# A change to a kernel

A Trainium2 kernel in Tile. Each change is traced through the code before it is run; then its result is given, and at the end why.

## The inputs

From the reference program:

~~~python
D_MODEL = 1024
BATCH = 1
SEQ = 1024
DEPTH = 1
NSA_HEADS = 8
NSA_KV_GROUPS = 2
NSA_HEAD_DIM = 64
CMP_BLOCK = 32
CMP_STRIDE = 16
CMP_HIDDEN = 128
SEL_BLOCK = 64
SEL_TOPK = 8
WINDOW = 512
Q_BLOCK = 128
GLA_HEADS = 4
GLA_DK = 64
GLA_DV = 128
GLA_CHUNK = 64
GLA_LOWRANK = 16
GLA_TAU = 16.0
D_FF = 2816
EPS = 1e-6
NEG_INF = -1e30
FORCE = 1e9
NSA_Q_W = NSA_HEADS * NSA_HEAD_DIM
NSA_KV_W = NSA_KV_GROUPS * NSA_HEAD_DIM
GLA_K_W = GLA_HEADS * GLA_DK
GLA_V_W = GLA_HEADS * GLA_DV
D_MIX = NSA_Q_W + GLA_V_W
IN_SPLITS = (NSA_Q_W, NSA_KV_W, NSA_KV_W, NSA_KV_W, NSA_KV_W, NSA_KV_W, NSA_KV_W, NSA_HEADS * 3, GLA_K_W, GLA_K_W, GLA_V_W, GLA_V_W, GLA_LOWRANK)
D_IN_PROJ = sum(IN_SPLITS)
kernel_name = 'nsa_gla_macaron_hybrid'
_drawn_inputs = setup_inputs
def setup_inputs(seed: int = 0) -> dict:
    key = jax.random.key(seed)
    ks = jax.random.split(key, 24)
    f32 = jnp.float32
    def nrm(k, shape, scale):
        return jax.random.normal(k, shape, f32) * scale
    def gain(k, n):
        return 1.0 + 0.02 * jax.random.normal(k, (DEPTH, n), f32)
    L = DEPTH
    return {
        'x': nrm(ks[0], (BATCH, SEQ, D_MODEL), 1.0),
        'ffn1_norm': gain(ks[1], D_MODEL),
        'ffn1_w_gate': nrm(ks[2], (L, D_MODEL, D_FF), D_MODEL ** -0.5),
        'ffn1_w_up': nrm(ks[3], (L, D_MODEL, D_FF), D_MODEL ** -0.5),
        'ffn1_w_down': nrm(ks[4], (L, D_FF, D_MODEL), D_FF ** -0.5),
        'mix_norm': gain(ks[5], D_MODEL),
        'w_in': nrm(ks[6], (L, D_MODEL, D_IN_PROJ), D_MODEL ** -0.5),
        'nsa_pe_k': nrm(ks[7], (L, CMP_BLOCK, NSA_HEAD_DIM), 0.02),
        'nsa_w1_k': nrm(ks[8], (L, CMP_BLOCK * NSA_HEAD_DIM, CMP_HIDDEN), (CMP_BLOCK * NSA_HEAD_DIM) ** -0.5),
        'nsa_w2_k': nrm(ks[9], (L, CMP_HIDDEN, NSA_HEAD_DIM), CMP_HIDDEN ** -0.5),
        'nsa_pe_v': nrm(ks[10], (L, CMP_BLOCK, NSA_HEAD_DIM), 0.02),
        'nsa_w1_v': nrm(ks[11], (L, CMP_BLOCK * NSA_HEAD_DIM, CMP_HIDDEN), (CMP_BLOCK * NSA_HEAD_DIM) ** -0.5),
        'nsa_w2_v': nrm(ks[12], (L, CMP_HIDDEN, NSA_HEAD_DIM), CMP_HIDDEN ** -0.5),
        'gla_w_a2': nrm(ks[13], (L, GLA_LOWRANK, GLA_K_W), GLA_LOWRANK ** -0.5),
        'gla_b_a': nrm(ks[14], (L, GLA_K_W), 0.1),
        'gla_norm': gain(ks[15], GLA_DV),
        'w_out': nrm(ks[16], (L, D_MIX, D_MODEL), D_MIX ** -0.5),
        'ffn2_norm': gain(ks[17], D_MODEL),
        'ffn2_w_gate': nrm(ks[18], (L, D_MODEL, D_FF), D_MODEL ** -0.5),
        'ffn2_w_up': nrm(ks[19], (L, D_MODEL, D_FF), D_MODEL ** -0.5),
        'ffn2_w_down': nrm(ks[20], (L, D_FF, D_MODEL), D_FF ** -0.5),
        'final_norm': 1.0 + 0.02 * jax.random.normal(ks[21], (D_MODEL,), f32),
    }
def setup_inputs(seed=0):
    import zlib
    import numpy as np
    out = dict(_drawn_inputs(seed))
    spreads = {}
    factors = {'ffn1_norm': 5.148,
     'mix_norm': 3.223,
     'nsa_pe_k': 200.0,
     'nsa_pe_v': 200.0,
     'gla_b_a': 3.404,
     'gla_norm': 21.069,
     'ffn2_norm': 29.276,
     'final_norm': 20.714}
    for name, (base, spread) in spreads.items():
        noise = np.random.default_rng([zlib.crc32(name.encode()), seed]).standard_normal(out[name].shape)
        drawn = base * np.exp(spread * noise) if base else spread * noise
        out[name] = __import__('jax').numpy.asarray(drawn.astype(out[name].dtype))
    for name, factor in factors.items():
        out[name] = (out[name] * factor).astype(out[name].dtype)
    return out
~~~

## The kernel

This version passes the check below. Parts that the changes do not touch are left out, as marked.

~~~python
from contextlib import ExitStack
import concourse.bass as bass
import concourse.tile as tile
from concourse import mybir
F32 = mybir.dt.float32
R32 = mybir.dt.float32r
BF = mybir.dt.bfloat16
I32 = mybir.dt.int32
AF = mybir.ActivationFunctionType
OP = mybir.AluOpType
AX = mybir.AxisListType
PSUM = bass.MemoryType.PSUM
D = 1024
T = 1024
KT = 8
FT = 22
EPS = 1e-6
NEG = -1e30
class Layer:
    def __init__(self, ctx, tc, ins, out, dbg):
        self.ctx, self.tc, self.nc = ctx, tc, tc.nc
        self.ins, self.out, self.dbg = ins, out, dbg
        nc = self.nc
        pool = lambda name, bufs=1, **kw: ctx.enter_context(tc.tile_pool(name=name, bufs=bufs, **kw))
        self.const = pool("const")
        self.ident = self.const.tile([128, 128], F32, name="ident")
        self.ones = self.const.tile([128, 1], F32, name="ones")
        self.gains = self.const.tile([128, 4, KT], F32, name="gains")
        self.mhalf = self.const.tile([128, 4], F32, name="mhalf")
        self.small = pool("small", 2)
        self.nt = pool("nt", 2)
        self.raw = pool("raw", 3)
        self.ps = pool("ps", 1, space=PSUM)
# ... lines 34 to 39 left out
        for _ in range(n):
# ... lines 41 to 51 left out
    def drain(self):
        while self.side:
            self.tick()
    def later(self, n):
        self.owed += n
    def weight(self, i):
        while self.wnext <= i:
            self.owed -= 1
            self.fetch()
        if any(w is self.wtile[i] for w, _ in self.wrest):
            self.settle()
        return self.wtile[i]
    def load_consts(self):
        nc = self.nc
        nc.vector.memset(self.ones, 1.0)
        nc.vector.memset(self.mhalf, -0.5)
        nc.gpsimd.dma_start(self.ident, self.ins["c_ident"])
        nc.gpsimd.dma_start(self.gains, self.ins["gains"])
        self.cg = self.const.tile([128, 256], F32, name="cg")
        nc.gpsimd.dma_start(self.cg, self.ins["c_gla"])
        self.gn = self.const.tile([128, 128], F32, name="gn")
        nc.gpsimd.dma_start(self.gn, self.ins["gla_norm"].to_broadcast([128, 128]))
    def open_inner(self, h=[]):
        self.inner = self.inner or ExitStack()
        pool = lambda name, bufs: self.inner.enter_context(self.tc.tile_pool(name=name, bufs=bufs))
        self.ring = [pool(f"w{i}", 2) for i in range(3)]
        hp = pool("hp", 1)
        return h + [hp.tile([128, 2, KT, 512], R32, name=f"h{i}") for i in range(len(h), 2)]
    def open_half(self):
        self.inner = ExitStack()
        hp = self.inner.enter_context(self.tc.tile_pool(name="h0p", bufs=1))
        return [hp.tile([128, 2, KT, 512], R32, name="h0")]
    def close_inner(self):
        self.inner.close()
        self.inner = None
    def pair(self):
        return self.ps.tile([128, 2, 512], F32, name="pair", tag="s", bufs=2)
    def one_bank(self, i):
        return self.ps.tile([128, 512], F32, name="bank", tag=f"b{i}")
    def bank(self):
        self.nbank += 1
        return self.one_bank(self.nbank % 3)
    def split(self, hi, lo, src):
        self.nc.scalar.activation(hi, src, AF.Copy)
        self.nc.vector.tensor_tensor(lo, src, hi.bitcast(F32), OP.subtract)
    def mm3(self, ps, w, x, first, last):
        mm = self.nc.tensor.matmul
        mm(ps, w[0], x[0], start=first, stop=False, skip_group_check=True)
        mm(ps, w[0], x[1], start=False, stop=False, skip_group_check=True)
        mm(ps, w[1], x[0], start=False, stop=last, skip_group_check=True)
    def weights(self, srcs):
        self.wsrc, self.wraw, self.wtile, self.wrest, self.wnext = list(srcs), {}, {}, [], 0
    def raws(self, i):
        for j in range(i, min(i + 3, len(self.wsrc))):
            if j not in self.wraw:
                self.wraw[j] = self.raw.tile([128, 1024], F32, name="raw", tag="raw")
                self.nc.sync.dma_start(self.wraw[j], self.wsrc[j])
    def fetch(self, n=1):
        for _ in range(n):
            i = self.wnext
            if i >= len(self.wsrc):
                return
            self.raws(i)
            w = self.ring[i % 6 // 2].tile([128, 2, 1024], R32, name="w", tag="w")
            self.settle()
            self.nc.scalar.activation(w[:, 0], self.wraw[i], AF.Copy)
            self.wrest.append((w, self.wraw[i]))
            self.wtile[i] = w
            self.wnext += 1
    def settle(self):
        for w, raw in self.wrest:
            self.nc.vector.tensor_tensor(w[:, 1], raw, w[:, 0].bitcast(F32), OP.subtract)
        self.wrest = []
    def squares(self, st, x, half, k, eng):
        nc = self.nc
        ts = slice(half * 512, half * 512 + 512)
        n = st["n"] = st.get("n", 0) + 1
        sq = self.nt.tile([128, 512], F32, name="acc", bufs=1) if n == 1 else self.nt.tile([128, 512], F32, name="sq")
        nc.scalar.activation(sq, x[:, k, ts], AF.Square)
        st.setdefault("sums", []).append(sq)
        if n > 2:
            acc, prev, _ = st["sums"]
            eng.tensor_tensor(acc, acc, prev, OP.add)
            del st["sums"][1]
    def rms(self, st):
        nc = self.nc
        ss = self.one_bank(3)[:, :4]
        for i, sq in enumerate(st["sums"]):
            for tt in range(4):
                nc.tensor.matmul(ss[:, tt:tt + 1], sq[:, tt * 128:tt * 128 + 128], self.ones,
                                 start=(i == 0 and tt == 0), stop=(i == 1 and tt == 3), skip_group_check=True)
        yield
        v = self.small.tile([128, 4], F32, name="v")
        nc.vector.tensor_scalar(v, ss, 1.0 / D, EPS, op0=OP.mult, op1=OP.add)
        r = self.small.tile([128, 4], F32, name="r")
# ... lines 147 to 150 left out
        for tt in range(4):
            nc.tensor.matmul(st["rb"][:, tt * 128:tt * 128 + 128], r[:, tt:tt + 1].to_broadcast([128, 128]),
                             self.ident, start=(tt == 0), stop=(tt == 3), skip_group_check=True)
        yield
    def norm(self, st, x, h, which, half):
# ... lines 156 to 161 left out
        for k in range(KT + 1):
            if rest:
                rest[0].tensor_tensor(*rest[1:], OP.subtract)
            if k < KT:
                hf = self.nt.tile([128, 512], F32, name="hf")
                nc.vector.scalar_tensor_tensor(hf, x[:, k, ts], self.gains[:, which, k:k + 1], st["rb"],
                                               op0=OP.mult, op1=OP.mult)
                nc.scalar.activation(h[half][:, 0, k], hf, AF.Copy)
                rest = (nc.vector if k % 2 else nc.gpsimd, h[half][:, 1, k], hf, h[half][:, 0, k].bitcast(F32))
            yield
    def ffn(self, x, h, w, post):
        nc, tc = self.nc, self.tc
        with ExitStack() as ctx:
            tmp = ctx.enter_context(tc.tile_pool(name="tmp", bufs=2))
            ap = ctx.enter_context(tc.tile_pool(name="ap", bufs=2))
            NC = FT // 2
            def gidx(c, j):
                return w + (4 * c if c < 2 else 6 * c - 2) + 2 * j
            def didx(c, j):
                return w + (6 * c + 8 if c < NC - 1 else 6 * NC - 2) + j
            def act(c, j, half, a):
                p = self.pair()
                t = tmp.tile([128, 512], F32, name="t")
# ... lines 185 to 195 left out
                self.split(a[:, 0], a[:, 1], t)
            def down(c, a, half, last=False, last_chunk=False):
                ts = slice(half * 512, half * 512 + 512)
                for ot in range(KT):
                    if not last_chunk:
                        p = self.one_bank(ot % 4)
                    else:
                        p = self.pair()[:, 0] if ot % 2 else self.bank()
                    os_ = slice(ot * 128, ot * 128 + 128)
                    for j in range(2):
# ... lines 206 to 214 left out
            for c in range(NC):
                a = {(j, half): ap.tile([128, 2, 512], R32, name=f"a{j}{half}")
                     for j in range(2) for half in range(2)}
                order = [(0, 0), (0, 1), (1, 0), (1, 1)] if c else [(0, 0), (1, 0), (0, 1), (1, 1)]
                for j, half in order:
                    if c == 0 and half:
                        self.drain()
                    act(c, j, half, a[j, half])
# ... lines 223 to 237 left out
    def fm(self, i, cols, h, half):
        p, w = self.bank(), self.weight(i)
        for k in range(KT):
            ks = slice(k * 128, k * 128 + cols)
            self.mm3(p[:cols], (w[:, 0, ks], w[:, 1, ks]), (h[half][:, 0, k], h[half][:, 1, k]),
                     k == 0, k == KT - 1)
            if k % 2:
                self.tick()
        return p
    def tm(self, p, ws, n, h, i, ks=range(KT), first=True, last=True):
        half, ts = i // 4, slice(i % 4 * 128, i % 4 * 128 + 128)
        per = 1024 // n
        mm = self.nc.tensor.matmul
        for k in ks:
            w = self.weight(ws + k // per)
            c = slice(k % per * n, k % per * n + n)
            a, b = h[half][:, 0, k, ts], h[half][:, 1, k, ts]
            f, l = first and k == 0, last and k == KT - 1
            mm(p, a, w[:, 0, c], start=f, stop=False, skip_group_check=True)
            mm(p, a, w[:, 1, c], start=False, stop=False, skip_group_check=True)
            mm(p, b, w[:, 0, c], start=False, stop=l, skip_group_check=True)
            if k % 2:
                self.tick()
    def gates_and_decays(self, gsT, gates, la, wa):
        nc = self.nc
        pg = self.pair()[:, 0].rearrange("p (i c) -> p i c", i=8)
        for i in range(8):
            nc.tensor.transpose(pg[:, i], gsT[:, i * 128:i * 128 + 128], self.ident[:64, :64])
        nc.scalar.activation(gates, pg[:, :, 32:64], AF.Tanh, scale=0.5)
        nc.vector.tensor_scalar(gates, gates, 0.5, 0.5, op0=OP.mult, op1=OP.add)
        yield
        zs = []
        for j in range(4):
# ... lines 271 to 273 left out
            for i in range(2):
                c = (2 * j + i) * 128
                nc.tensor.matmul(z[:, i], gsT[:32, c:c + 128], wa, start=(i == 0), stop=(i == 1),
                                 skip_group_check=True)
            nc.scalar.activation(la[:, 2 * j:2 * j + 2], z, AF.Abs)
            zs.append(z)
# ... lines 280 to 288 left out
    def gla(self, h, qk, la, gv, wr, og_dram, one, work):
        nc, tc, ins = self.nc, self.tc, self.ins
        triu, amask, gn = self.cg[:, :128], self.cg[:, 128:].bitcast(I32), self.gn
        S = [one.tile([128, 2, 256], F32, name=f"S{i}") for i in range(2)]
        A_sb = [one.tile([128, 4, 128], F32, name=f"A{i}") for i in range(2)]
        qz = [one.tile([128, 2, 2, 128], F32, name=f"qz{i}") for i in range(2)]
        for t in S[:1] + A_sb + qz:
            nc.vector.memset(t, 0.0)
        def decay(i):
            ts = slice(i * 128, i * 128 + 128)
            st = D[i] = {"p": self.pair()}
            b = st["p"][:, 0, :256].rearrange("p (a t) -> p a t", a=2)
            for pr in range(2):
                nc.tensor.matmul(b[:, pr], la[:, i, pr * 128:pr * 128 + 128], triu,
                                 start=(pr == 0), stop=(pr == 1), skip_group_check=True)
            return b
        def decay2(i, b):
            ts = slice(i * 128, i * 128 + 128)
            eb = work.tile([128, 2, 128], F32, name="eb", bufs=3)
            nc.scalar.activation(eb, b, AF.Exp)
            ki = work.tile([128, 2, 128], F32, name="ki")
            nc.scalar.activation(ki, b, AF.Exp, scale=-1.0)
            bl = work.tile([128, 4, 1], F32, name="bl")
            b4 = b.rearrange("p a (c t) -> p (a c) t", c=2)
            nc.vector.tensor_copy(bl, b4[:, :, 63:64])
            es = work.tile([128, 4, 64], F32, name="es")
# ... lines 315 to 320 left out
        def decay3(i):
            ts = slice(i * 128, i * 128 + 128)
            for j in range(2):
                s = slice(j * 64, j * 64 + 64)
                nc.gpsimd.tensor_tensor(qz[i % 2][s, :, j], qk[s, 0:2, ts], D[i]["eb"][s], OP.mult)
        def scores(i, p):
            A = p[:, 1].rearrange("p (h t) -> p h t", h=4)
            for pr in range(2):
                nc.tensor.matmul(A[:, 2 * pr:2 * pr + 2], D[i]["ki"][:, pr], qz[i % 2][:, pr],
                                 start=True, stop=True)
            kp = p[:, 0, 256:].rearrange("p (a t) -> p a t", a=2)
            for pr in range(2):
                nc.tensor.transpose(kp[:, pr], D[i]["kst"][:, pr], self.ident)
            return A, kp
        def scores2(i, A, kp):
            am = A_sb[i % 2]
            nc.vector.copy_predicated(am, amask[:, None, :].to_broadcast([128, 4, 128]), A)
            kt = work.tile([128, 2, 128], F32, name="kt")
            nc.scalar.activation(kt, kp, AF.Copy)
            D[i].update(am=am, kt=kt)
        def update(kt, v):
            kv = self.pair().rearrange("p c (a v) -> p c a v", a=2)
            for c in range(2):
                cs = slice(c * 64, c * 64 + 64)
                for pr in range(2):
                    nc.tensor.matmul(kv[:, c, pr], kt[cs, pr], v[cs, pr * 256:pr * 256 + 256],
                                     start=True, stop=True)
            return kv
        def inter(i, c, o, eb, kv):
            cs = slice(c * 64, c * 64 + 64)
            if i or c:
                for hd in range(4):
                    nc.tensor.matmul(o[cs, hd], qz[i % 2][:, hd // 2, hd % 2, cs],
                                     S[c][:, hd // 2, hd % 2 * 128:hd % 2 * 128 + 128],
                                     start=False, stop=(c == 1 and hd == 3), skip_group_check=True)
            if i < 7 or c == 0:
                for pr in range(2):
                    nc.vector.scalar_tensor_tensor(S[1 - c][:, pr], S[c][:, pr],
                                                   eb[:, pr, c * 64 + 63:c * 64 + 64], kv[:, c, pr],
                                                   op0=OP.mult, op1=OP.add)
        def finish(i, o, sg):
            og = self.nt.tile([128, 512], F32, name="acc", bufs=1).rearrange("p (h t) -> p h t", h=4)
            nc.scalar.activation(og, o, AF.Square)
            ss = work.tile([128, 4], F32, name="ss")
            nc.vector.tensor_reduce(ss, og, AX.X, OP.add)
            nc.vector.tensor_scalar(ss, ss, 4.0 / 128, 4.0 * EPS, op0=OP.mult, op1=OP.add)
            nc.gpsimd.tensor_tensor(ss, ss, self.mhalf, OP.pow)
            og = self.nt.tile([128, 512], F32, name="sq").rearrange("p (h t) -> p h t", h=4)
            for hd in range(4):
                nc.vector.scalar_tensor_tensor(og[:, hd], o[:, hd], ss[:, hd:hd + 1], sg[:, hd],
                                               op0=OP.mult, op1=OP.mult)
            return og
        def out(i, og):
            pT = self.one_bank(3)
            for hd in range(4):
                nc.tensor.transpose(pT[:, hd * 128:hd * 128 + 128], og[:, hd], self.ident)
            ot = work.tile([128, 2, 512], R32, name="ot", bufs=1)
            self.split(ot[:, 0], ot[:, 1], pT)
            half, ts = i // 4, slice(i % 4 * 128, i % 4 * 128 + 128)
            for s in range(2):
                nc.sync.dma_start(og_dram[half][:, s, 4:8, ts],
                                  ot[:, s].bitcast(F32).rearrange("p (h t) -> p h t", h=4))
        def lead():
            for i in range(2):
                b = decay(i)
                decay2(i, b)
                yield
                decay3(i)
                yield
                yield
            p = self.pair()
            sc = scores(0, p)
            scores2(0, *sc)
            yield
# ... lines 395 to 397 left out
        for i in range(8):
# ... lines 399 to 406 left out
            if i < 7:
                sc = scores(i + 1, p)
            if b is not None:
                decay2(i + 2, b)
            if sc:
# ... lines 412 to 415 left out
            for hd in range(4):
                nc.tensor.matmul(o[:, hd], am[:, hd], gv[:, i, hd * 128:hd * 128 + 128],
                                 start=(hd == 0), stop=False, skip_group_check=True)
            inter(i, 0, o, eb, kv)
            self.tm(pr, wr, 512, h, i, range(4, 8))
            sg = work.tile([128, 4, 128], F32, name="sg", bufs=1)
# ... lines 422 to 427 left out
            nc.gpsimd.tensor_tensor(sg, sg, gn[:, None, :].to_broadcast([128, 4, 128]), OP.mult)
            if og is not None:
                out(i - 1, og)
            og = finish(i, o, sg)
# ... lines 432 to 434 left out
    def compress(self, X, K1c, K2c, Vc, one):
        nc, tc, ins = self.nc, self.tc, self.ins
        kx = one.tile([128, 64], F32, name="kx")
# ... lines 438 to 442 left out
        W = []
        for b in range(2):
            W.append([one.tile([128, 16, 128], F32, name="w1"), one.tile([128, 64], F32, name="w2"),
                      one.tile([128, 16], F32, name="pe")])
# ... lines 447 to 449 left out
        for b, (w1, w2, pe) in enumerate(W):
# ... lines 451 to 453 left out
            for j in range(16):
                nc.tensor.matmul(pz, w1[:, j], X[b][:, :, j:j + 8 * 62 + 1:8], start=(j == 0), stop=False,
                                 skip_group_check=True)
                nc.tensor.matmul(p[:, 128:129], w1[:, j], pe[:, j:j + 1], start=False, stop=(j == 15),
                                 skip_group_check=True)
                if j % 8 == 7:
                    yield
            pb = one.tile([128, 1], F32, name="pb")
            nc.vector.tensor_copy(pb, p[:, 128:129])
            z = one.tile([128, 126], F32, name="z")
            nc.vector.tensor_scalar(z, p[:, :126], pb, None, op0=OP.add)
            u = one.tile([128, 126], F32, name="u")
# ... lines 466 to 471 left out
            c = one.tile([64, 128], F32, name="c")
            p2 = pair[:, 1]
            yield
            if b == 0:
                nc.tensor.matmul(p2[:64, :126], w2, u, start=True, stop=True)
                nc.scalar.activation(c[:, :126], p2[:64, :126], AF.Copy, scale=0.5)
                cv = c[:, :126].rearrange("p (g n) -> p g n", g=2)
# ... lines 479 to 481 left out
            else:
                for g in range(2):
                    nc.tensor.matmul(p2[:63, g * 64:g * 64 + 64], u[:, g * 63:g * 63 + 63], w2,
                                     start=True, stop=True)
                nc.scalar.activation(c[:63], p2[:63, :128], AF.Copy, scale=0.5)
                for g in range(2):
                    s = slice(g * 64, g * 64 + 63)
                    cg = c[:63, g * 64:g * 64 + 64]
                    hi = one.tile([64, 64], R32, name="hi")
# ... lines 491 to 493 left out
    def queries(self, w, q0, h, Q1d, Q2d, K2, masks, st):
        nc, tc, ins = self.nc, self.tc, self.ins
        cm, idb, cs = masks
        kx = st.tile([128, 1024], F32, name="kx")
        nc.sync.dma_start(kx[64:], ins["c_kx"])
        nc.sync.dma_start(cs, ins["c_sel"])
        def fill():
            for b in range(2):
                for g in range(2):
                    if b == 0:
                        nc.gpsimd.tensor_copy(K2[b, g][64:], kx[64:])
                    else:
                        nc.gpsimd.tensor_copy(K2[b, g][64:96], kx[64:96])
                        nc.gpsimd.memset(K2[b, g][96:].bitcast(F32), 0.0)
            ca = st.tile([128, 1024], F32, name="kx")[:, :768]
            nc.sync.dma_start(ca, ins["c_mask"])
            nc.gpsimd.tensor_copy(cm, ca)
            nc.gpsimd.tensor_copy(idb, self.ident)
        for r in range(4):
            for half in range(2):
                p = self.fm(w + r, 128, h, half) if r else q0[half]
                q = st.tile([128, 2, 512], R32, name="q", bufs=2)
                qf = st.tile([128, 512], F32, name="qf", bufs=2)
# ... lines 517 to 526 left out
    def keys(self, w, h, K1, K2, V, side):
# ... lines 528 to 540 left out
        for j in range(4):
# ... lines 542 to 544 left out
            for i in range(2):
                nc.scalar.activation(V[:, 2 * j + i, :, :64], p[:, i], AF.Copy)
                nc.vector.tensor_tensor(V[:, 2 * j + i, :, 64:], p[:, i],
                                        V[:, 2 * j + i, :, :64].bitcast(F32), OP.subtract)
    def compressed(self, b, Q1, Q2, res, masks, small, wide, out, select=None):
        nc = self.nc
        cm, idb, cs = masks
        mc = cm[:, 256 + b * 64:256 + b * 64 + 64]
        many = lambda t: t[:, :, None].to_broadcast([128, 8, 64])
        s = self.one_bank(3).rearrange("p (h n) -> p h n", h=8)
        nc.tensor.matmul(s, idb, mc[:, None, :].to_broadcast([128, 8, 64]), start=True, stop=False,
                         skip_group_check=True)
        for r in range(4):
            for g in range(2):
                i = 2 * r + g
                nc.tensor.matmul(s[:, i], Q1[:, r, g], self.K1c[:, g], start=False, stop=False,
                                 skip_group_check=True)
                nc.tensor.matmul(s[:, i], Q2[:, r, g], self.K2c[:, g], start=False, stop=(i == 7),
                                 skip_group_check=True)
            yield
        yield
        nm = small("nm")
        nc.vector.tensor_reduce(nm, s, AX.X, OP.max)
        yield
        p = wide("pc")
        nc.vector.tensor_tensor(p, s, many(nm), OP.subtract)
        yield
        yield
        nc.scalar.activation(p, p, AF.Exp)
        yield
        yield
        den = small("den")
        nc.vector.tensor_reduce(den, p, AX.X, OP.add)
        yield
        nc.vector.reciprocal(den, den)
        if b == 0:
            nc.vector.tensor_scalar(den, den, cs[:, 384:385], None, op0=OP.mult)
        gc = small("gc")
        nc.vector.tensor_copy(gc.rearrange("p (r g) -> p r g", g=2),
                              self.gates[:, b, :24].rearrange("p (g r c) -> p r g c", g=2, r=4)[:, :, :, 0])
        if select:
            nc.gpsimd.tensor_tensor(p, p, many(den), OP.mult)
            pg = wide("pg")
            nc.gpsimd.tensor_tensor(pg, p, many(gc), OP.mult)
            yield
            yield from select(b, p, Q2)
        else:
            nc.vector.tensor_tensor(gc, gc, den, OP.mult)
            pg = p
            nc.gpsimd.tensor_tensor(pg, p, many(gc), OP.mult)
# ... lines 595 to 597 left out
        for r in range(4):
            nc.tensor.transpose(pT[:, r * 128:r * 128 + 128],
                                pg[:, 2 * r:2 * r + 2].rearrange("p g n -> p (g n)"), self.ident)
        yield
# ... lines 602 to 606 left out
    def attention(self, queries, Q, res, K1, K2, V, og_dram, h0, masks):
        nc, tc, ins, gates, Vc = self.nc, self.tc, self.ins, self.gates, self.Vc
        with ExitStack() as ctx:
            pp = ctx.enter_context(tc.tile_pool(name="pp", bufs=6))
            tp = ctx.enter_context(tc.tile_pool(name="tp", bufs=5))
            one = ctx.enter_context(tc.tile_pool(name="one", bufs=1))
            sp = ctx.enter_context(tc.tile_pool(name="sp", bufs=2))
            cm, idb, cs = masks
            md, mw = cm[:, :128], cm[:, 128:256]
            keep = cs[:, 0:64].rearrange("p (b s) -> p b s", b=4)
            add = cs[:, 64:128].rearrange("p (b s) -> p b s", b=4)
            tri = cs[:, 128:384].rearrange("p (j i) -> p j i", i=16)
            selT = one.tile([128, 2, 128], F32, name="selT")
            nc.vector.memset(selT, 0.0)
            cnt = [0, 0]
            def tbank():
                cnt[0] += 1
                return self.one_bank(cnt[0] % 2)
            def select(b, p, Q2):
                yield
                ip = sp.tile([128, 2, 16, 4], F32, name="ip", bufs=1)
                pr = p.rearrange("p (r g) n -> p g n r", g=2)
                nc.vector.tensor_reduce(ip.rearrange("p g s f -> p g (s f)"), pr, AX.X, OP.add)
                yield
                im = sp.tile([128, 2, 16], F32, name="im")
                nc.vector.tensor_reduce(im, ip, AX.X, OP.add)
                nc.vector.tensor_tensor(im[:, :, 1:], im[:, :, 1:], ip[:, :, :15, 3], OP.add)
                nc.vector.tensor_tensor(im, im, keep[:, b - 4, None, :].to_broadcast([128, 2, 16]), OP.mult)
# ... lines 635 to 637 left out
                rk = sp.tile([128, 2, 16], F32, name="rk")
                for g in range(2):
                    vi = im[:, g, None, :].to_broadcast([128, 16, 16])
                    vj = im[:, g, :, None].to_broadcast([128, 16, 16])
                    c1 = sp.tile([128, 16, 16], F32, name="c1", bufs=1)
                    c2 = sp.tile([128, 16, 16], F32, name="c2", bufs=1)
                    nc.vector.tensor_tensor(c1, vi, vj, OP.is_equal)
                    yield
                    nc.vector.tensor_tensor(c2, vi, vj, OP.is_gt)
                    nc.gpsimd.tensor_tensor(c1, c1, tri, OP.mult)
                    nc.gpsimd.tensor_tensor(c1, c1, c2, OP.add)
                    yield
                    yield
                    nc.vector.tensor_reduce(rk[:, g], c1, AX.X, OP.add)
                    yield
                nc.vector.tensor_scalar(sel, rk, 7.5, NEG, op0=OP.is_ge, op1=OP.mult)
                for _ in range(4):
                    yield
                sT = self.one_bank(3)
                for g in range(2):
                    nc.tensor.transpose(sT[:, g * 128:g * 128 + 128], selT[:, g], self.ident)
                yield
                for g in range(2):
                    nc.vector.tensor_copy(Q2[96:, :, g],
                                          sT[96:, None, g * 128:g * 128 + 128].to_broadcast([32, 4, 128]))
                    yield
            def soft(b, br, rs, g, Q1, Q2):
                lo = max(0, b - 4) if br else 0
                n = (b + 1 - lo) * 128
                nr = len(rs)
                nch = 2 if n > 512 else 1
                w = n // nch
                s = self.pair()
                for i, r in enumerate(rs):
                    for c in range(nch):
                        k0 = lo * 128 + c * w
                        for q, kk in ((Q1, K1), (Q2, K2)):
                            nc.tensor.matmul(s[:, i + c, :w], q[:, r, g], kk[br, g][:, k0:k0 + w], start=(q is Q1),
                                             stop=False, skip_group_check=True)
                    masks = [(n - 128, md)]
                    if br and b >= 4:
                        masks.append((0, mw))
                    for m0, m in masks:
                        c = i + m0 // w
                        o0 = m0 % w
                        nc.tensor.matmul(s[:, c, o0:o0 + 128], idb, m, start=False, stop=True, skip_group_check=True)
                sv = s[:, :nr * nch, :w]
                if nr * n > 640 or (nr == 1 and not br):
                    p = pp.tile([128, 1024], F32, name="p", tag="p0")
                else:
                    p = pp.tile([128, 640], F32, name="p", tag="p1")
                p = p[:, :nr * n].rearrange("p (r n) -> p r n", r=nr)
                den = sp.tile([128, 2], F32, name="den1", bufs=4)
                nm = sp.tile([128, 2], F32, name="nm1", bufs=4)
                def top():
                    if nr == 1:
                        nc.vector.tensor_reduce(nm[:, :1], sv, AX.XY, OP.max, negate=True)
                    else:
                        nc.vector.tensor_reduce(nm, sv, AX.X, OP.max, negate=True)
                def exp():
                    for i in range(nr):
                        nc.scalar.activation(p[:, i].rearrange("p (c w) -> p c w", c=nch), sv[:, i * nch:i * nch + nch],
                                             AF.Exp, bias=nm[:, i:i + 1], accum_out=den[:, i:i + 1])
                def scale():
                    rd = sp.tile([128, 2], F32, name="rd", bufs=4)
                    nc.vector.reciprocal(rd[:, :nr], den[:, :nr])
                    for i, r in enumerate(rs):
                        hd = g * 4 + r
                        gt = gates[:, b, hd * 3 + 1 + br:hd * 3 + 2 + br]
                        nc.gpsimd.tensor_scalar(p[:, i], p[:, i], rd[:, i:i + 1], gt, op0=OP.mult, op1=OP.mult)
                return dict(p=[p[:, i] for i in range(nr)], lo=lo, nk=n // 128, top=top, exp=exp, scale=scale)
            mm = nc.tensor.matmul
            late, slot = [], [0]
            def flush(keep=0):
                while len(late) > keep:
                    if keep and late[0][0] and ends and ends[-1][1] == slot[0]:
                        return
                    late.pop(0)[1]()
            def tiles(b, br, g, P, st):
                lo, nk = P[0]["lo"], P[0]["nk"]
                heads = [p for u in P for p in u["p"]]
                def step(k):
                    cnt[0] += 1
                    t = self.one_bank(cnt[0] % 2)
                    for r in range(4):
                        nc.tensor.transpose(t[:, r * 128:r * 128 + 128], heads[r][:, k * 128:k * 128 + 128],
                                            self.ident)
                    yield
                    pt = tp.tile([128, 2, 512], R32, name="pt", tag="pt")
                    nc.scalar.activation(pt[:, 0], t, AF.Copy)
                    yield
                    nc.vector.tensor_tensor(pt[:, 1], t, pt[:, 0].bitcast(F32), OP.subtract)
                    def product():
                        if br and k == 0:
                            st["o", g] = self.one_bank(2)
                            for i in range(2):
                                mm(st["o", g], Vc[:, g], st["pc"][:, i], start=(i == 0), stop=False,
                                   skip_group_check=True)
                        o, v = st["o", g], V[:, lo + k, 2 * br + g]
                        last = not br and k == nk - 1
                        mm(o, v, pt[:, 0], start=False, stop=False, skip_group_check=True)
                        mm(o, v, pt[:, 1], start=False, stop=last, skip_group_check=True)
                        if last:
                            ends.append((collect(b, g, o), slot[0]))
                            next(ends[-1][0])
                    late.append((br and k == 0, product))
                    yield
                return [step(k) for k in range(nk)]
            def collect(b, g, o):
                f = self.nt.tile([128, 512], F32, name="sq")
                nc.scalar.activation(f, o, AF.Copy)
                yield
                lo = self.nt.tile([128, 512], F32, name="hf")[:64]
                nc.scalar.activation(lo, f[64:], AF.Copy)
                yield
                nc.gpsimd.tensor_tensor(lo, f[:64], lo, OP.add)
                yield
                hi = self.nt.tile([128, 512], F32, name="hf")[:64]
                nc.scalar.activation(hi.bitcast(R32), lo, AF.Copy)
                yield
                nc.gpsimd.tensor_tensor(lo.bitcast(R32), lo, hi, OP.subtract)
                half, ts = b // 4, slice(b % 4 * 128, b % 4 * 128 + 128)
                eng = nc.gpsimd if (b, g) == (7, 1) else nc.sync
                for s, t in enumerate((hi, lo)):
                    eng.dma_start(og_dram[half][g * 64:g * 64 + 64, s, 0:4, ts],
                                  t.rearrange("p (r t) -> p r t", r=4))
            ends = []
            units = [(b, g, br, rs) for b in range(8) for g in range(2) for br in (1, 0)
                     for rs in (((0, 1), (2, 3)) if b < 4 else ((0,), (1,), (2,), (3,)))]
            def step_ends():
                for e in list(ends):
                    if next(e[0], ends) is ends:
                        ends.remove(e)
            def scores(n):
                if n >= len(units):
                    return None
                b, g, br, rs = units[n]
                if rs[0] == 0 and br and g == 0 and b:
                    self.drain()
                    if b < 7:
                        Q[b + 1] = queries(b + 1)
                return soft(b, br, rs, g, *Q[b])
            work, done, prev, P = [], [], None, {}
            nxt = scores(0)
            for n, (b, g, br, rs) in enumerate(units):
                cur, slot[0] = nxt, n
                for d in done:
                    d[0] += 1
                if done and done[0][0] > (3 if b > 4 else 2):
                    work += done.pop(0)[1]
                    quota, owed = len(work) * len(rs) / 4, 0.5
                take = []
                if work:
                    owed += quota
                    take = [work.pop(0) for _ in range(min(int(owed), len(work)))]
                    owed -= len(take)
                def side():
                    if b < 7:
                        self.tick(len(rs))
                cur["top"]()
                if prev:
                    prev["scale"]()
                for t in 2 * take[:2]:
                    next(t)
                cur["exp"]()
                side()
                for t in take[:2]:
                    next(t)
                nxt = scores(n + 1)
                side()
                flush(2)
                for t in take[2:]:
                    for _ in range(3):
                        next(t)
                flush(2)
                side()
                prev = cur
                step_ends()
                P.setdefault((b, g, br), []).append(cur)
                if rs[-1] == 3:
                    done.append([0, tiles(b, br, g, P[b, g, br], res[b])])
                if 0 < b < 7 and br and 2 in rs and g == 0:
                    self.side.append(self.compressed(
                        b + 1, *Q[b + 1], res[b + 1], masks, lambda n: sp.tile([128, 8], F32, name=n),
                        lambda n: sp.tile([128, 8, 64], F32, name=n, bufs=1),
                        lambda: tp.tile([128, 2, 512], R32, name="pct", tag="pct", bufs=2),
                        select if b >= 3 else None))
                if (b, g, br, rs[0]) == (7, 0, 1, 0):
                    self.weights(self.wproj)
                    self.raws(0)
                if (b, g, br, rs[0]) == (5, 0, 1, 0):
                    for s in range(2):
                        for k in range(0, KT, 4):
# ... lines 831 to 839 left out
            flush()
        return step_ends, ends
    def mixer(self, x, h, w, free_x, new_x):
        nc, tc, ins = self.nc, self.tc, self.ins
        xs = self.xs
        Q1d = self.dram.tile([8, 128, 4, 2, 128], F32, name="Q1d")
        Q2d = self.dram.tile([8, 64, 4, 2, 128], F32, name="Q2d")
        og = [self.dram.tile([128, 2, KT, 512], F32, name=f"og{i}") for i in range(2)]
        gates, K1c, K2c, Vc = self.gates, self.K1c, self.K2c, self.Vc
        with ExitStack() as c2:
            gp = c2.enter_context(tc.tile_pool(name="gp", bufs=1))
            la = gp.tile([128, 8, 256], F32, name="la")
            qk = gp.tile([128, 4, T], F32, name="qk")
            with ExitStack() as c1:
                one = c1.enter_context(tc.tile_pool(name="one", bufs=1))
                gsT = one.tile([64, T], F32, name="gsT")
                unit = one.tile([64, 1], F32, name="unit")
                nc.gpsimd.dma_start(unit, ins["c_unit"])
                X = [one.tile([128, 2, 512], F32, name=f"X{b}") for b in range(2)]
                def ev(i, half, p):
# ... lines 860 to 862 left out
                    elif i > 2:
                        nc.scalar.activation(qk[:, i - 3, ts], p, AF.Copy, scale=0.125 if i < 5 else 1.0)
                    else:
                        p2 = p.rearrange("p (t e) -> p t e", e=2)
                        for g in range(2):
                            for e in range(2):
                                f = nc.vector.tensor_copy if e else nc.scalar.copy
                                f(X[i - 1][e * 64:e * 64 + 64, g, half * 256:half * 256 + 256],
                                  p2[g * 64:g * 64 + 64, :, e])
                for half in range(2):
                    if half:
                        self.drain()
                    for i in range(3 if half else 5):
                        ev(i, half, self.fm(w + i, 64 if i == 0 else 128, h, half))
                        if half:
                            self.later(1)
                free_x()
                cp = c1.enter_context(tc.tile_pool(name="cp", bufs=2))
                wa = cp.tile([32, 256], F32, name="wa", bufs=1)
                nc.gpsimd.dma_start(wa, ins["w_a2"])
                comp = self.compress(X, K1c, K2c, Vc, cp)
                next(comp)
                self.side += [self.gates_and_decays(gsT, gates, la, wa), comp]
                for i, half in ((3, 1), (4, 1), (5, 0), (5, 1), (6, 0), (6, 1)):
# ... lines 887 to 890 left out
            gq = c2.enter_context(tc.tile_pool(name="gq", bufs=1))
            work = c2.enter_context(tc.tile_pool(name="work", bufs=2))
            gv = gq.tile([128, 8, 512], F32, name="gv")
            gla = self.gla(h, qk, la, gv, w + 11, og, gq, work)
            next(gla)
            for i in range(8):
                p = self.one_bank(i % 2)
# ... lines 898 to 900 left out
            self.drain()
            next(gla)
            q0 = []
            for half in range(2):
# ... lines 905 to 908 left out
        with ExitStack() as c3:
            kp = c3.enter_context(tc.tile_pool(name="kp", bufs=1, side="right"))
            K1 = {(b, g): kp.tile([128, T], R32, name=f"K1{b}{g}") for b in range(2) for g in range(2)}
            K2 = {(b, g): kp.tile([128, T], R32, name=f"K2{b}{g}") for b in range(2) for g in range(2)}
            vp = c3.enter_context(tc.tile_pool(name="vp", bufs=1, side="right"))
            V = vp.tile([128, 8, 4, 128], R32, name="V")
            cm = vp.tile([128, 768], BF, name="cm")
            idb = vp.tile([128, 128], BF, name="idb")
            cs = vp.tile([128, 4 * 32 + 256 + 1], F32, name="cs")
            masks = cm, idb, cs
            with tc.tile_pool(name="st", bufs=1, side="right") as st:
                self.queries(w + 15, q0, h, Q1d, Q2d, K2, masks, st)
            qp = c3.enter_context(tc.tile_pool(name="qp", bufs=2, side="right"))
            def queries(b):
                Q1 = qp.tile([128, 4, 2, 128], R32, name="Q1")
                Q2 = qp.tile([128, 4, 2, 128], R32, name="Q2")
                nc.gpsimd.dma_start(Q1, Q1d[b])
                nc.gpsimd.dma_start(Q2[:64], Q2d[b])
                nc.gpsimd.dma_start(Q2[64:], ins["c_qx"][b])
                return Q1, Q2
            Q = {b: queries(b) for b in range(2)}
            res = {b: {} for b in range(8)}
            side = [self.compressed(
                b, *Q[b], res[b], masks, lambda n: self.small.tile([128, 8], F32, name=n),
                lambda n: self.nt.tile([128, 512], F32, name="hf").rearrange("p (h n) -> p h n", h=8),
                lambda: self.raw.tile([128, 1024], F32, name="raw", tag="raw").bitcast(R32)
# ... lines 935 to 938 left out
            h = self.open_half()
            step_ends, ends = self.attention(queries, Q, res, K1, K2, V, og, h[0], masks)
        h = self.open_inner(h)
        x = new_x()
# ... lines 943 to 946 left out
        self.fetch(2)
        while ends:
            step_ends()
            self.fetch(1)
# ... lines 951 to 954 left out
        load(1)
        self.dump("o0", h[0].bitcast(F32))
        self.dump("o1", h[1].bitcast(F32))
        return x, h
    def dump(self, name, t):
        if name in self.dbg:
            self.nc.sync.dma_start(self.dbg[name], t)
    def run(self, ffn=True):
        nc, tc, ins = self.nc, self.tc, self.ins
        st = [None]
        def new_x():
            st[0] = ExitStack()
            p = st[0].enter_context(tc.tile_pool(name="xp", bufs=1, side="right"))
            return p.tile([128, KT, T], F32, name="x")
        def free_x():
            st[0].close()
        def order(w):
            r = [w[f, m] for f in range(4) for m in range(2)]
            for c in range(FT // 2 - 1):
                r += [w[2 * c + j, 2] for j in range(2)]
                if c + 2 < FT // 2:
                    r += [w[2 * c + 4 + j, m] for j in range(2) for m in range(2)]
            return r + [w[FT - 2, 2], w[FT - 1, 2]]
        self.gates = self.const.tile([128, 8, 32], F32, name="gates")
        self.K1c = self.const.tile([128, 2, 64], R32, name="K1c")
        self.K2c = self.const.tile([128, 2, 64], R32, name="K2c")
        self.Vc = self.const.tile([128, 2, 128], R32, name="Vc")
        w1 = order(ins["w_f1"])
        n1, nin = len(w1), ins["w_in"].shape[0]
        self.wproj = [ins["w_out"][i % KT] for i in range(KT + 2)] + order(ins["w_f2"])
        x = new_x()
# ... lines 986 to 995 left out
        def first(half):
            for k in range(KT):
                self.squares(ns[half], x, half, k, nc.vector)
                yield
            self.fetch(2)
            yield from self.norm(ns[half], x, h, 0, half)
# ... lines 1002 to 1006 left out
        self.xs = self.dram.tile([128, KT, T], F32, name="xs")
        def post(half, ot):
            self.squares(ns2[half], x, half, ot, nc.gpsimd if half else nc.vector)
            if ot % 4 == 3:
                ts, ks = slice(half * 512, half * 512 + 512), slice(ot - 3, ot + 1)
                nc.sync.dma_start(self.xs[:, ks, ts], x[:, ks, ts])
            if ot == KT - 1:
                self.drain()
                self.side.append(self.norm(ns2[half], x, h, 1, half))
# ... lines 1016 to 1031 left out
        def finish(half):
            ts = slice(half * 512, half * 512 + 512)
            yield from self.rms(ns4[half])
            for k in range(KT):
                nc.vector.scalar_tensor_tensor(x[:, k, ts], x[:, k, ts], self.gains[:, 3, k:k + 1],
                                               ns4[half]["rb"], op0=OP.mult, op1=OP.mult)
                nc.sync.dma_start(self.out[:, k, ts], x[:, k, ts])
                if k % 2:
                    yield
        def post2(half, ot):
            self.squares(ns4[half], x, half, ot, nc.vector)
            if ot == KT - 1:
                self.side.append(finish(half))
# ... lines 1045 to 1048 left out
def build(tc, ins, out, dbg=None, **kw):
    with ExitStack() as ctx:
        Layer(ctx, tc, ins, out, dbg or {}).run(**kw)
def pack(inputs):
# ... lines 1053 to 1064 left out
    at = dict(q=0, kc=512, vc=640, ks=768, vs=896, kw=1024, vw=1152, gn=1280, gq=1304, gk=1560, gv=1816,
              gr=2328, ga=2840)
    col = lambda n, o=0, m=128: w[:, at[n] + o:at[n] + o + m]
    zero = lambda m: np.zeros((D, m), np.float32)
    feat = lambda c: c.reshape(8, 128, 128).transpose(1, 0, 2).reshape(128, 1024)
    rows = lambda c: list(c.reshape(c.shape[1] // 128, 1024 // c.shape[1], 128, c.shape[1])
                          .transpose(0, 2, 1, 3).reshape(-1, 128, 1024))
    tiles = [feat(np.concatenate([col("ga", 0, 16), zero(16), col("gn", 0, 24), zero(72)], 1))]
# ... lines 1073 to 1099 left out
    same = (i[:, None] <= i[None]) & (i[:, None] // 64 == i[None] // 64)
# ... lines 1101 to 1133 left out
def kernel(**inputs):
    import numpy as np
    import concourse.bacc as bacc
    from concourse.bass_utils import run_bass_kernel_spmd
    nc = bacc.Bacc("TRN2", target_bir_lowering=False, num_devices=1)
    arrays, ins = {}, {}
    for name, a in pack(inputs).items():
        arrays[f"in_{name}_dram"] = a
        ins[name] = nc.dram_tensor(f"in_{name}_dram", a.shape, mybir.dt.from_np(a.dtype),
                                   kind="ExternalInput").ap()
    out = nc.dram_tensor("out_0_dram", (128, KT, T), F32, kind="ExternalOutput").ap()
# ... lines 1145 to 1150 left out
~~~

## The check

Each version is built for the chip and then run in the instruction-level simulator with its race detector on. The run must end, and the outputs must be finite and agree with the reference within bounds. A version can fail by a data race, a semaphore race, a deadlock, NaN or inf, wrong values, a read of memory that it has not written, or a refusal by the build. The simulator fills memory that was never written with NaN and refuses most reads of bytes that still belong to an earlier tile. Tile gives a tile its slot at its first write; tiles of one tag take their slots in the order in which the code first writes them, while other ready work may be reordered; a deadlock over slots is found when the kernel is built. The race detector takes semaphore waits and drains, with what follows from them, as order. Queue order serves between TensorE's matmuls and transposes, except in the row-tile case below; on another engine it does not order a compute instruction's write after an earlier compute instruction's read, whatever the distance. It also counts as data races, when nothing orders them, two engines on one PSUM bank and 32-partition quadrant, reads included; two matmuls from different row tiles of one tiling mode into one bank and quadrant; and two Pool instructions in which different Q7 cores both read or both write the same 16 partitions, the cores being counted from each operand's start partition. A wait on an engine's compute instruction covers its earlier compute instructions. Most reads of SBUF or PSUM bytes last written under another tensor's name are refused, padding included.

## Change 1, to the kernel above

~~~diff
--- before.py
+++ after.py
@@ -668,38 +668,42 @@
                 nch = 2 if n > 512 else 1
                 w = n // nch
                 s = self.pair()
+                if nr == 4:
+                    s = s.rearrange("p c (i w) -> p (c i) w", i=2)
+                per = 2 if nr == 4 else 1
                 for i, r in enumerate(rs):
                     for c in range(nch):
                         k0 = lo * 128 + c * w
                         for q, kk in ((Q1, K1), (Q2, K2)):
-                            nc.tensor.matmul(s[:, i + c, :w], q[:, r, g], kk[br, g][:, k0:k0 + w], start=(q is Q1),
-                                             stop=False, skip_group_check=True)
+                            nc.tensor.matmul(s[:, i + c, :w], q[:, r, g], kk[br, g][:, k0:k0 + w],
+                                             start=(q is Q1 and i % per == 0), stop=False, skip_group_check=True)
                     masks = [(n - 128, md)]
                     if br and b >= 4:
                         masks.append((0, mw))
                     for m0, m in masks:
                         c = i + m0 // w
                         o0 = m0 % w
-                        nc.tensor.matmul(s[:, c, o0:o0 + 128], idb, m, start=False, stop=True, skip_group_check=True)
+                        nc.tensor.matmul(s[:, c, o0:o0 + 128], idb, m, start=False, stop=(i % per == per - 1),
+                                         skip_group_check=True)
                 sv = s[:, :nr * nch, :w]
                 if nr * n > 640 or (nr == 1 and not br):
                     p = pp.tile([128, 1024], F32, name="p", tag="p0")
                 else:
                     p = pp.tile([128, 640], F32, name="p", tag="p1")
                 p = p[:, :nr * n].rearrange("p (r n) -> p r n", r=nr)
-                den = sp.tile([128, 2], F32, name="den1", bufs=4)
-                nm = sp.tile([128, 2], F32, name="nm1", bufs=4)
+                den = sp.tile([128, 4], F32, name="den1", bufs=4)
+                nm = sp.tile([128, 4], F32, name="nm1", bufs=4)
                 def top():
                     if nr == 1:
                         nc.vector.tensor_reduce(nm[:, :1], sv, AX.XY, OP.max, negate=True)
                     else:
-                        nc.vector.tensor_reduce(nm, sv, AX.X, OP.max, negate=True)
+                        nc.vector.tensor_reduce(nm[:, :nr], sv, AX.X, OP.max, negate=True)
                 def exp():
                     for i in range(nr):
                         nc.scalar.activation(p[:, i].rearrange("p (c w) -> p c w", c=nch), sv[:, i * nch:i * nch + nch],
                                              AF.Exp, bias=nm[:, i:i + 1], accum_out=den[:, i:i + 1])
                 def scale():
-                    rd = sp.tile([128, 2], F32, name="rd", bufs=4)
+                    rd = sp.tile([128, 4], F32, name="rd", bufs=4)
                     nc.vector.reciprocal(rd[:, :nr], den[:, :nr])
                     for i, r in enumerate(rs):
                         hd = g * 4 + r
@@ -763,11 +767,11 @@
                                   t.rearrange("p (r t) -> p r t", r=4))
             ends = []
             units = [(b, g, br, rs) for b in range(8) for g in range(2) for br in (1, 0)
-                     for rs in (((0, 1), (2, 3)) if b < 4 else ((0,), (1,), (2,), (3,)))]
+                     for rs in (((0, 1, 2, 3),) if b < 2 else ((0, 1), (2, 3)) if b < 4 else ((0,), (1,), (2,), (3,)))]
             def step_ends():
-                for e in list(ends):
-                    if next(e[0], ends) is ends:
-                        ends.remove(e)
+                for _ in range(2 * len(ends) - 1):
+                    if ends and next(ends[0][0], ends) is ends:
+                        ends.pop(0)
             def scores(n):
                 if n >= len(units):
                     return None
~~~

### Trace

1. Inventory, in diff order.
 - `s` is viewed as [128, 4, 256] over the two banks of a pair when `nr == 4`; `per` is 2 there, else 1.
 - Score matmuls take `start=(q is Q1 and i % per == 0)`; mask matmuls take `stop=(i % per == per - 1)`.
 - `den1`, `nm1` and `rd` widen from 2 to 4 floats, and `top` reduces into `nm[:, :nr]`.
 - `units` gives b = 0, 1 one four-head unit per (g, br). This touches the `p0`, `p1` and `pt` slots and the `done`, `work`, `late` and `ends` lists.
 - `step_ends` advances only `ends[0]`, with 2·len−1 steps per call. This touches the `sq` and `hf` slots.

2. Shapes of the four-head unit. For b=0, lo=0, n=128, nch=1, w=128; for b=1, n=w=256, and 256 columns are exactly one quarter of the pair. Heads 0 and 1 lie in the first bank, 2 and 3 in the second, so no matmul crosses a bank. Mask for b=1: m0=128, c=i, o0=128, which is the last 128 columns of that head. For b=0, c=i and o0=0. The second mask needs b≥4. The rearranged dims have strides 512 and 256, which merge, and `sv` is [128,4,w].

3. Do the written bits survive two heads in one bank? Head 0's Q1 matmul has start, which the Trainium skill says clears the bits of the whole 2 KiB bank on the quadrants written. Head 0's Q2 and mask matmuls then add on its own columns 0..w−1. Head 1's Q1 matmul has no start and finds columns 256.. clear, so it overwrites; its Q2 and mask add. Only one start is issued per bank, and head 2 starts the other bank. TensorE matmuls write in issue order. A swap of heads by readiness has no cause: head 1's Q1 matmul reads the same `Q1` tile and `kk` tile as head 0's. `decay` uses the same idiom, `start=(pr == 0)`. For nr of 1 or 2, `i % 1` is 0, giving the old flags.

4. Softmax pieces. `top` with nr=4 writes four maxima from [128,4,w]; nr=2 writes columns 0:2. `exp` reads `nm[:, i:i + 1]` and writes `den[:, i:i + 1]`, i up to 3, inside the widened tiles. `reciprocal` covers `:nr` only, so no unwritten column is read. With nch=1, `sv[:, i:i + 1]` is [128,1,w], matching `p[:, i]`. The p sizes are 512 floats in `p1` for b=0 and exactly 1024 in `p0` for b=1. Growth is 8 bytes of data in each of 12 small slots, which are padded to 32 bytes a partition either way.

5. Unit numbering. b=0 is n0..n3, b=1 is n4..n7, b=2 is n8..n15. `rs[0] == 0`, `rs[-1] == 3` and `2 in rs` all hold for (0,1,2,3), so the drain, `done` and `compressed` triggers still fire. `heads` collects four entries from the single unit, in order 0..3.

6. When is work taken? An entry appended at n is popped at n+3. n=3: quota 1·4/4=1, owed 1.5, take one. n=7: n4 has two tiles, quota 2, take two. n=8: n5, len(rs)=2, quota 1, take 1, one left. n=9: three in work, quota 1.5, owed 2, take 2. n=10: likewise, take 2. n=11: owed 1.5, take the last. n=12 pops n9. `quota` is set before its first use at n=3.

7. Slots of `p`. In b=0, units n−3..n hold `p1`: four of six. For `p0`: at n=10 live are n6..n10, five; at n=11 n7..n11, five; at n=13 n8..n13, six, the n8/n9 transposes being issued before or around the next first write at n=14. `bufs=6` covers it with no seventh first write placed ahead of a needed reader.

8. Slots of `pt` (five). `late` by hand: n=5 flushes n0; n=6 flushes n1 (last, first collect); n=7 adds two, flushes n2 and n3 (second collect); n=8 flushes 4a; n=9 flushes 4b, 5a; n=10 flushes 5b, then the guard stops at 6a, leaving three; n=11 adds one, four live, flushes two; n=12 adds two and flushes 7a, 7b. The peak over these iterations is four.

9. Bank 2. Is n2's `one_bank(2)` opened before the previous output is read out? `next(ends[-1][0])` issues the copy to `f` directly after the last product, and the next opening product comes after it in code, so the copy is the release it waits on.

10. Is `st["pc"]` present when n0's product runs at n=5? `scores(4)`, in iteration 3, drains `self.side` first. How the initial two `compressed` generators are driven is left out, but n0's old product (issued around iteration 6) already ran before the old drain at iteration 7, so they cannot have depended on that drain. For b=2, `compressed` is appended at n4 and drained by `scores(8)` in iteration 7, well before b=2 products.

11. `Q` slots, two. `queries(2)` runs in `scores(4)`; the last b=0 score, n3, was issued in iteration 2. The old readers precede the new write.

12. `step_ends`. Each collect needs four steps after its first. n=6: one step for the first. n=7: two ends, three steps, finishing the first. n=8, 9: one step each for the second. n=10: two ends, three steps: two finish the second, one goes to the third. n=11: one. n=12: three again. `if ends and` covers emptying in mid-loop, and an empty list gives `range(-1)`.
 Could `sq` or `hf` deadlock? `f` is last read at the third step; the third `f` at n=10 follows the first's add at n=7, so two slots suffice. `lo` and `hi` are now issued collect by collect, each waiting only on earlier stores. `flush` reads `ends[-1]` before `step_ends` pops in that slot, so the guard is unchanged.

13. Are half-0 stores issued before the load at (5,0,1,0)? The b=3 collects end within b=4, which has 16 units. Two fresh collects need four calls, as before. In `mixer`, `while ends` still makes at least one step per call. Lines 831 to 839 are left out, but every call of the new function progresses.

14. Weighing. No new race appears: GpSimd operands in `collect` keep partitions 0..63, and VectorE and ScalarE on `s` are ordered through `nm`. The riskiest access is head 1's startless write in a shared bank, closed by `start=(q is Q1 and i % per == 0)`. A pass is expected; what remains open is scheduling in unprinted lines.

Verdict before the run: it passes the check (chance of passing: 86 in 100).

### Result

The version passed the check.

## Why change 1 passed

A near version deadlocked:

~~~text
DeadlockException: Deadlock detected!
Tile hf_7416 (needed by I-7417, InstActivation from kernel.py::760) is waiting for a slot of tag 'hf' (without tag= or offset=, a tile's tag is its name) of pool 'nt' (bufs=2); all of that tag's slots are held by hf_7328, hf_7382.
Tile bank_7466 (needed by I-7467, InstMatmult from kernel.py::727) is waiting for a slot of tag 'b0' of pool 'ps' (bufs=1); all of that tag's slots are held by bank_7424.
If the tiles on a line above must be live at the same time, raise bufs= for their tag or give some of them another tag.
  line 1149, in kernel: with tile.TileContext(nc) as tc:
~~~

From that version to this one:

~~~diff
--- before.py
+++ after.py
@@ -770,7 +770,7 @@
                      for rs in (((0, 1, 2, 3),) if b < 2 else ((0, 1), (2, 3)) if b < 4 else ((0,), (1,), (2,), (3,)))]
             def step_ends():
-                for e in list(ends):
-                    if next(e[0], ends) is ends:
-                        ends.remove(e)
+                for _ in range(2 * len(ends) - 1):
+                    if ends and next(ends[0][0], ends) is ends:
+                        ends.pop(0)
             def scores(n):
                 if n >= len(units):
~~~

The easiest place to break was the two-slot tag `hf`. Each `collect` writes `lo` and later `hi` in it, and `lo` frees only after the DMAs that end that collect.

Merging heads for `b < 2` brings collects closer. The first two start at n=6 and n=7; in the passing kernel, by the same count, at 10 and 13, so its `for e in list(ends)` loop issued the first `hi` before the second `lo`.

With that loop kept, n=6 issues the first `lo`, n=7 the second `lo`, and n=8 asks for the first `hi`. Both slots then hold `lo` tiles, and the first is released only by work behind that `hi`. The message fits: `hf_7416`, an InstActivation, waits while `hf_7328` and `hf_7382` hold both slots. That these are the `hi` and the two `lo` tiles is likely. The wait of `bank_7466` is likely a consequence, ScalarE's copies queuing behind it.

The passing version steps only `next(ends[0][0], ends)`, so a collect's `lo` and `hi` both precede the next `lo`. The rule, from the check and the message: tiles of one tag take slots in code order, so a tile must not find all of its tag's slots held by tiles whose release needs that tile itself or a later one of that tag.

On a chip. No chip run of this version is shown, and a pass in the simulator leaves that open.

The trace in hindsight. The forecast was right. Step 12 decided it: "`lo` and `hi` are now issued collect by collect". Its step counts hold on recount.

Step 10 is false: the "old product (issued around iteration 6)". The old units' tiles enter `late` at 4, 6 and 8, so `flush(2)` first releases one at iteration 8, after the old drain at iteration 7. The inference that it did not depend on that drain falls. The drain in iteration 3 still precedes the new product at n=5, if the initial generators stand in `self.side`; that rests on left-out lines.

Step 14 names the startless write as riskiest; the near version broke at `hf` instead. The pass settles the doubts about slots and `st["pc"]`.

To carry over. When a change brings generators that each take two tiles of one two-slot tag closer together, list the tag's first writes in issue order and check that no generator's first tile comes between another's first and second tiles.
